# A change to a kernel

A Trainium2 kernel in raw Bass. Each change is traced through the code before it is run; then its result is given, and at the end why.

## The inputs

From the reference program:

~~~python
D_MODEL = 1024
BATCH = 1
SEQ = 512
DEPTH = 2
N_MIXERS = 4
HEAD_DIM = 64
ROPE_THETA = 10000.0
NORM_EPS = 1e-6
PLE_DIM = 256
Q_BLOCK = 128
NEG_INF = -1e30
DIFF_HEADS = D_MODEL // (2 * HEAD_DIM)
DIFF_VDIM = 2 * HEAD_DIM
DIFF_IN = 4 * DIFF_HEADS * HEAD_DIM + DIFF_HEADS * DIFF_VDIM
DIFF_OUT = DIFF_HEADS * DIFF_VDIM
DIFF_LAMBDA_STD = 0.1
NSA_HEADS = D_MODEL // HEAD_DIM
NSA_GROUPS = 4
NSA_CMP_LEN = 32
NSA_CMP_STRIDE = 16
NSA_CMP_HIDDEN = 128
NSA_SLC_BLOCK = 64
NSA_TOPN = 16
NSA_N_LOCAL = 2
NSA_WINDOW = 512
NSA_Q_CHUNK = 16
NSA_FORCE_BONUS = 1e4
NSA_IN = NSA_HEADS * HEAD_DIM + 6 * NSA_GROUPS * HEAD_DIM + 3 * NSA_HEADS
NSA_OUT = NSA_HEADS * HEAD_DIM
MOBA_HEADS = D_MODEL // HEAD_DIM
MOBA_BLOCK = 256
MOBA_TOPK = 3
MOBA_Q_CHUNK = 8
MOBA_IN = 3 * MOBA_HEADS * HEAD_DIM
MOBA_OUT = MOBA_HEADS * HEAD_DIM
DIL_PATTERNS = ((128, 1), (512, 4), (2048, 16))
DIL_HEADS = 8
DIL_Q_BLOCK = 64
DIL_IN = len(DIL_PATTERNS) * 3 * DIL_HEADS * HEAD_DIM
~~~

The reference program's inputs, by name, type and shape:

~~~text
x: float32 [1, 512, 1024]
p: float32 [2, 1, 512, 256]
positions: int32 [1, 512]
norm_gains: float32 [2, 4, 1024]
ple_norm_g: float32 [2, 1024]
ple_gate_w: float32 [2, 1024, 1024]
ple_proj_w: float32 [2, 256, 1024]
ffn_w_up: float32 [2, 1024, 5632]
ffn_conv_w: float32 [2, 3, 5632]
ffn_conv_b: float32 [2, 5632]
ffn_w_down: float32 [2, 2816, 1024]
diff_w_in: float32 [1, 1024, 3072]
diff_w_out: float32 [1, 1024, 1024]
diff_lam_q1: float32 [1, 64]
diff_lam_k1: float32 [1, 64]
diff_lam_q2: float32 [1, 64]
diff_lam_k2: float32 [1, 64]
diff_subln_g: float32 [1, 128]
nsa_w_in: float32 [1, 1024, 2608]
nsa_w_out: float32 [1, 1024, 1024]
nsa_ck_pos: float32 [1, 32, 64]
nsa_ck_w1: float32 [1, 32, 64, 128]
nsa_ck_w2: float32 [1, 128, 64]
nsa_cv_pos: float32 [1, 32, 64]
nsa_cv_w1: float32 [1, 32, 64, 128]
nsa_cv_w2: float32 [1, 128, 64]
moba_w_in: float32 [0, 1024, 3072]
moba_w_out: float32 [0, 1024, 1024]
dil_w_in: float32 [0, 1024, 4608]
dil_w_out: float32 [0, 512, 1024]
~~~

## The kernel

This version passes the check below. Parts that the changes do not touch are left out, as marked.

~~~python
from contextlib import ExitStack, contextmanager
import math
import numpy as np
import concourse.bass as bass
import concourse.mybir as mybir
F32 = mybir.dt.float32
F32R = mybir.dt.float32r
BF16 = mybir.dt.bfloat16
I32 = mybir.dt.int32
ALU = mybir.AluOpType
ACT = mybir.ActivationFunctionType
AX = mybir.AxisListType
P = 128
SEQ = 512
D = 1024
TT = SEQ // P
KT = D // P
HEAD = 64
HALF = D // 2
# ... lines 20 to 27 left out
GROUPS = 4
GHEADS = D // HEAD // GROUPS
ORDER = (0, 3, 1, 2)
DEEP = 3
CMP_LEN = 32
CMP_STRIDE = 16
N_CMP = (SEQ - CMP_LEN) // CMP_STRIDE + 1
N_PAD = 32
# ... lines 36 to 41 left out
PARTS = 4
# ... lines 43 to 59 left out
class Chain:
    def __init__(self, engine, sem):
        self.engine, self.sem, self.base, self.n = engine, sem, 0, 0
    def step(self, ins):
        ins.then_inc(self.sem, 1)
        self.n += 1
# ... lines 66 to 68 left out
    def wait(self, last):
        self.engine.wait_ge(self.sem, self.base + self.n - last)
    @contextmanager
    def loop(self, start, end, per):
        before = self.base + self.n
# ... lines 74 to 78 left out
def trunk(nc, x_in, w_in, const_in, gain_in, conv_in, subln_in, lam_in, pos_in, pT_in, w1_in,
          cpos_in, w2_in, out):
    ctx = ExitStack()
    with ctx:
# ... lines 83 to 85 left out
        nT_hi = sb("nT_hi", [P, KT, SEQ], F32R)
        nT_lo = sb("nT_lo", [P, KT, SEQ], F32R)
# ... lines 88 to 90 left out
        cosT = sb("cosT", [P, SEQ])
        sinT = sb("sinT", [P, SEQ])
# ... lines 93 to 107 left out
        y0 = sb("y0", [P, TT, HALF])
        nm = sb("nm", [P, TT, 2])
        sums = sb("sums", [P, 2, TT, 2])
# ... lines 111 to 114 left out
        cst = sb("cst", [P, 3, TT * GHEADS])
        def overlay(*parts):
            with ExitStack() as on:
                return [sb(*part, on=on) for part in parts]
        const, pos_i, ang, turn, xn0, red, lam_v, lam_p = overlay(
            ("const", [P, C_ALL], F32), ("pos_i", [P, SEQ], I32), ("ang", [P, SEQ], F32),
            ("turn", [P, SEQ], F32), ("xn0", [P, TT, D], F32), ("red", [P, SEQ], F32), ("lam_v", [P, 4, HEAD], F32), ("lam_p", [P, 2, HEAD], F32))
        (V, oT0_hi, oT0_lo, qT0, qT1, kT0, kT1, sh, t1, pr, amix, pT, o_raw, o_nrm, o_sq) = overlay(
            ("V", [P, TT, D], F32), ("oT0_hi", [P, KT, SEQ], F32R), ("oT0_lo", [P, KT, SEQ], F32R),
            ("qT0", [P, SEQ], F32), ("qT1", [P, SEQ], F32), ("kT0", [P, SEQ], F32), ("kT1", [P, SEQ], F32),
            ("sh", [P, SEQ], F32), ("t1", [P, SEQ], F32),
            ("pr", [P, 2, SEQ], F32), ("amix", [P, 2, SEQ], F32), ("pT", [P, 2, SEQ], F32),
            ("o_raw", [P, TT, P], F32), ("o_nrm", [P, TT, P], F32), ("o_sq", [P, TT, P], F32))
        qT, kT = [qT0, qT1], [kT0, kT1]
        hT_hi, hT_lo = overlay(("hT_hi", [P, FT, SEQ], F32R), ("hT_lo", [P, FT, SEQ], F32R))
        room = ("xn", [P, D], F32)
        xn, pe_raw, pe_hi, pe_lo, sg = overlay(
# ... lines 132 to 156 stand in the diff
        A, B = [banks_a[:, n, :] for n in range(4)], [banks_b[:, n, :] for n in range(4)]
        names = """
        x_in0 x_in1 x_in2 x_in3 consts_in gain_in gpost_in conv_in lamv_in pos_in sub_in
        w_in0 w_in1 w_in2 w_in3 w_hi_done w_lo_done units_done tile_done
        consts_ready rope_in rope_tab lam_sum lam_exp lam_ready
        std_done xn_done xT_done nhi_done nlo_done x_updated
        ysq_done y0_done ystd_done xfirst_done v_done
        qrope_done krope_done scores_done negmax_done probs_done mix_done mixT_done ovar_done orinv_done pT_done pv_done
# ... lines 165 to 174 stand in the diff
        S = {n: ctx.enter_context(nc.semaphore(n)) for n in names}
        block = ctx.enter_context(nc.Block())
        def tok(t):
# ... lines 178 to 183 stand in the diff
            if q == 0:
                return ((A[0], A[1]), (A[2], A[3]), (B[0], B[1]), (B[2], B[3]))[t]
            return (B[2], B[3]) if t == TT - 1 else (B[0], B[1])
        def normed(q, t):
            return xn0[:, t, :] if q == 0 else xn[:, :]
        @block.sync
        def _(sp):
# ... lines 191 to 194 left out
            with sp.Fori(1, UNITS // RAW) as i:
                for r in range(RAW):
                    sp.wait_ge(S["w_lo_done"], i * (PARTS * RAW) + PARTS * (r + 1 - RAW))
                    sp.dma_start(w_raw[r][:, :], w_in[bass.ds(i * RAW + r, 1), :, :].rearrange("a p n -> (a p) n"))\
# ... lines 199 to 207 left out
        def _(pool):
            chain = Chain(pool, S["chain_pool"])
            link = chain.link
            for n, c in enumerate((-0.5, 1.5)):
                link(pool.memset(coef[:, n, :], c))
            def low(k, slot, u1, parts=range(PARTS)):
                pool.wait_ge(S["w_hi_done"], u1)
                for part in parts:
                    cols = slice(part * D // PARTS, (part + 1) * D // PARTS)
                    pool.tensor_tensor(w_lo[slot][:, cols], w_raw[k % RAW][:, cols], w_hi[slot][:, cols].bitcast(F32),
                                       ALU.subtract).then_inc(S["w_lo_done"], 1)
# ... lines 219 to 225 left out
            def o_normed(h):
# ... lines 227 to 229 left out
                for n in range(NEWTON):
                    link(pool.tensor_tensor(e, y, y, ALU.mult))
                    link(pool.tensor_tensor(e, e, v, ALU.mult))
                    link(pool.tensor_tensor(e, e, coef[:, 1, :], ALU.add))
                    last = pool.tensor_tensor(y, y, e, ALU.mult)
                    if n < NEWTON - 1:
                        link(last)
                last.then_inc(S["orinv_done"], 1)
# ... lines 238 to 253 left out
            def weigh(g, n):
                m, c, k = sequence[n]
                qt = ORDER[k]
                width = (qt + 1) * P
                pool.wait_ge(S["gstat_done"], 16 * g + n + 1)
                for j in range(2):
                    cols = gp[:, n % DEEP, j, 0:width]
                    gate = gates[:, qt, bass.ds(12 * g + (3 * (2 * m + j) + 1 + c), 1)]
                    pool.tensor_scalar(cols, cols, grec[:, n % 4, j:j + 1], gate, ALU.mult, ALU.mult)\
                        .then_inc(S["gnorm_done"], 1)
# ... lines 264 to 274 left out
        def _(act):
            chain = Chain(act, S["chain_act"])
            link = chain.link
            def signal(ins, name, value):
                ins.then_inc(S[name], 1)
                act.wait_ge(S[name], value)
            def w_high(u, i=0, per=0):
# ... lines 282 to 286 left out
                act.activation(w_hi[u % RING][:, :], w_raw[u % RAW][:, :], ACT.Copy).then_inc(S["w_hi_done"], 1)
# ... lines 288 to 357 left out
            def mlp(layer, name):
                U = PLAN[name]
                def pair(i, p, peeled):
# ... lines 361 to 462 left out
            def exps(h, p, qt):
                for c in range(2):
# ... lines 465 to 469 left out
                    signal(act.activation((scores, pr[:, qt % 2, 0:n])[c], scores, ACT.Exp,
                                          bias=nm[:, qt, c:c + 1],
                                          accum_out=sums[:, p, qt, c:c + 1]),
# ... lines 473 to 490 left out
            def head(h, p, first=False, keys=True, queries=True, i=0, per=0, u=0):
# ... lines 492 to 502 left out
                if not first:
# ... lines 504 to 511 left out
            head(0, 0, first=True, u=UH + 3)
            with chain.loop(0, (DIFF_HEADS - 4) // 2, 2) as i:
# ... lines 514 to 528 left out
            for dst, src in ((w1k[:, :, :], w1_in[0, :, :, :]), (w1v[:, :, :], w1_in[1, :, :, :]), (w2[:, :, :], w2_in),
                             (KR[:, :, GROUPS, :], cpos_in[0, :, :, :]), (VR[:, :, GROUPS, :], cpos_in[1, :, :, :])):
                act.dma_start(dst, src).then_inc(S["cmpw_in"], 16)
            gains(4, None)
            for g in range(GROUPS):
                w_high(PLAN["cmp"] + RING + g)
                for odd in range(2):
                    act.activation(VR[side(odd), :, g, :], by_token(A[g][HEAD:P, :], odd), ACT.Copy)\
                        .then_inc(S["shifted_done"], 1)
            w_high(PLAN["cmp"] + RING + GROUPS)
            act.wait_ge(S["units_done"], PLAN["branch"] + 1)
            signal(act.activation(gT[:, :], B[2], ACT.Sigmoid), "gsig_done", 1)
            act.wait_ge(S["pad_ready"], 1)
            for n, (kv, dst) in enumerate(((1, hid_v), (0, hid_k))):
                act.wait_ge(S["hid_done"], n + 1)
                link(act.activation(cbias[:, kv:kv + 1], A[kv][:, GROUPS * N_CMP:GROUPS * N_CMP + 1], ACT.Copy))
                signal(act.activation(dst[:, :, 0:N_CMP], A[kv][:, 0:GROUPS * N_CMP].rearrange("p (g n) -> p g n", g=GROUPS),
                                      ACT.Gelu_apprx_tanh, bias=cbias[:, kv:kv + 1]), "gelc_done", n + 1)
            act.wait_ge(S["gatesT_done"], 1)
            link(act.activation(gates[:, :, :], A[3].rearrange("p (t n) -> p t n", t=TT)[:, :, 0:3 * D // HEAD],
                                ACT.Copy))
            act.wait_ge(S["kv_done"], 2)
            for m in range(2):
                chain.step(act.activation(kcmp[side(m), :, :], A[2][0:HEAD, 0:P].rearrange("p (g n) -> p g n", g=GROUPS),
                                          ACT.Copy))
# ... lines 554 to 588 stand in the diff
                        signal(act.activation(Q[2 * n + m][side(m), :], B[n][side(m), :], ACT.Copy), "ghi_done",
# ... lines 590 to 596 stand in the diff
                w_high(u + 2, i, per)
                act.wait_ge(S["groupkv_done"], 3 * g + 3)
                for c in range(2):
                    signal(act.activation(Kh[side(c), c, :], B[2][side(c), :], ACT.Copy), "ghi_done", 8 * g + 4 + c + 1)
                for c in range(2):
                    signal(act.activation(Kh[side(1 - c), c, :], Kh[side(c), c, :].bitcast(F32), ACT.Copy), "ghi_done",
                           8 * g + 6 + c + 1)
                act.wait_ge(S["glo_done"], 6 * g + 6)
                for c in range(2):
                    signal(act.activation(Kl[side(1 - c), c, :], Kl[side(c), c, :].bitcast(F32), ACT.Copy), "gkx_done",
# ... lines 607 to 637 stand in the diff
            output_norm(3, 4, "down1", FT, 5)
            embed(1, None, 5)
        @block.vector
        def _(dve):
            chain = Chain(dve, S["chain_dve"])
            link = chain.link
            def signal(ins, name, value):
                ins.then_inc(S[name], 1)
                dve.wait_ge(S[name], value)
            def prepare(q, t):
                if t == 0:
                    dve.wait_ge(S["gain_in"], 16 * (q + 1))
                elif q:
# ... lines 651 to 653 left out
                for half in range(2):
                    cols = slice(HALF * half, HALF * half + HALF)
                    dve.scalar_tensor_tensor(normed(q, t)[:, cols], x[:, t, cols], rinv[:, t:t + 1], g_pre[:, cols],
                                             ALU.mult, ALU.mult).then_inc(S["xn_done"], 1)
            def nT_low(q, t):
                for b, bank in enumerate(xT_banks(q, t)):
                    dve.wait_ge(S["nhi_done"], 8 * q + 2 * t + b + 1)
                    signal(dve.tensor_tensor(nT_lo[:, 4 * b:4 * b + 4, tok(t)],
                                             bank.rearrange("p (k n) -> p k n", k=4),
                                             nT_hi[:, 4 * b:4 * b + 4, tok(t)].bitcast(F32), ALU.subtract),
                           "nlo_done", 8 * q + 2 * t + b + 1)
            def output_norm(r, phase, name, n, q):
                U = PLAN[name]
                dve.wait_ge(S["gpost_in"], 16 * (r + 1))
                for t in range(TT):
                    dve.wait_ge(S["ysq_done"], 4 * r + t + 1)
                    signal(dve.tensor_tensor(y0[:, t, :], B[t], g_post[:, 0:HALF], ALU.mult), "y0_done", 4 * r + t + 1)
                def update(t):
# ... lines 672 to 674 left out
                    dve.scalar_tensor_tensor(x[:, t, 0:HALF], y0[:, t, :], scale, x[:, t, 0:HALF], ALU.mult, ALU.add)\
                        .then_inc(S["xfirst_done"], 1)
                    link(dve.scalar_tensor_tensor(A[t], A[t], scale, g_post[:, HALF:D], ALU.mult, ALU.mult))
                    signal(dve.tensor_tensor(x[:, t, HALF:D], x[:, t, HALF:D], A[t], ALU.add), "x_updated",
# ... lines 679 to 697 left out
            def mlp(layer, name):
                def pair(i, p):
                    j = 2 * i + p
                    def taps(v, dst, bank):
# ... lines 702 to 705 left out
                        last = dve.scalar_tensor_tensor(dst[:, 2:SEQ], bank[:, 0:SEQ - 2], conv[:, bass.ds(4 * f, 1)],
# ... lines 707 to 783 left out
            def maxima(qt, b, scores, negmax, step):
                n = (qt + 1) * P
                dve.wait_ge(S[scores], 2 * step + 2)
# ... lines 787 to 800 left out
            def o_variance(h, p):
# ... lines 802 to 809 left out
                signal(dve.tensor_scalar(y, y, -1.0, float(0x5F3759DF), ALU.mult, ALU.add), "ovar_done", h + 1)
            def oT_low(h):
                dve.wait_ge(S["oThi_done"], h + 1)
                signal(dve.scalar_tensor_tensor(
                    oT0_lo[:, bass.ds(h, 1), :].rearrange("p a n -> p (a n)"), A[2][:, :], subg[:, :],
                    oT0_hi[:, bass.ds(h, 1), :].rearrange("p a n -> p (a n)").bitcast(F32), ALU.mult, ALU.subtract),
# ... lines 816 to 820 left out
            def head(h, p, first=False, keys=True, queries=True):
# ... lines 822 to 825 left out
                if not first:
# ... lines 827 to 833 left out
                if not first:
# ... lines 835 to 840 left out
            head(0, 0, first=True)
            with chain.loop(0, (DIFF_HEADS - 4) // 2, 2 * (12 + 3 + 3 + 5)) as i:
# ... lines 843 to 852 left out
            for g in range(GROUPS):
                dve.wait_ge(S["units_done"], PLAN["cmp"] + g + 1)
                bank = A[g][0:HEAD, :]
                link(dve.tensor_tensor(kt1[:, :], bank, sinT[0:HEAD, :], ALU.mult))
                chain.step(dve.tensor_tensor(bank, bank, cosT[0:HEAD, :], ALU.mult))
                link(dve.stream_shuffle(ksh[:, :], kt1[:, :], [(n + 16) % 32 for n in range(32)]))
                for odd in range(2):
# ... lines 860 to 873 stand in the diff
                U = PLAN["group"]
                flat = "p t h n -> p (t h) n"
                def over_heads(mask):
# ... lines 877 to 886 stand in the diff
                    signal(dve.reciprocal(grec[:, n % 4, :], grec[:, n % 4, :]), "gstat_done", 16 * g + n + 1)
# ... lines 888 to 895 stand in the diff
                            signal(dve.tensor_tensor(Q[2 * n + m][side(1 - m), :], B[n][side(m), :],
                                                     Q[2 * n + m][side(m), :].bitcast(F32), ALU.subtract), "glo_done",
                                   6 * g + 2 * n + m + 1)
                    if n == 1 and first:
                        dve.wait_ge(S["kchi_done"], 1)
                        dve.tensor_tensor(kc[:, :, 1, :], kcmp[:, :, :], kc[:, :, 0, :].bitcast(F32), ALU.subtract)\
                            .then_inc(S["kclo_done"], 1)
                        dve.wait_ge(S["cm_in"], 16)
                        link(dve.tensor_scalar(cm[:, 1, :], cm[:, 0, :], -MASKED, MASKED, ALU.mult, ALU.add))
                for c in range(2):
                    dve.wait_ge(S["ghi_done"], 8 * g + 4 + c + 1)
                    dve.tensor_tensor(Kl[side(c), c, :], B[2][side(c), :], Kh[side(c), c, :].bitcast(F32),
                                      ALU.subtract).then_inc(S["glo_done"], 1)
                dve.wait_ge(S["csc_done"], g + 1)
                for m in range(2):
                    ts_ = slice(2 * m, 2 * m + 2)
                    both = A[m].rearrange("p (t h b n) -> p t h b n", t=2, h=GHEADS, b=2)
                    for b, other in ((1, over_heads(cm[:, 1, :])[:, ts_]), (0, sc[:, ts_, :, :])):
                        link(dve.tensor_tensor(sc[:, ts_, :, :], both[:, :, :, b, :], other, ALU.add))
                link(dve.tensor_reduce(cst[:, 0, :], sc[:, :, :, :].rearrange(flat), AX.X, ALU.max))
                signal(dve.tensor_tensor(sc[:, :, :, :].rearrange(flat), sc[:, :, :, :].rearrange(flat),
                                         cst[:, 0, :].unsqueeze(2).broadcast_to([P, TT * GHEADS, N_PAD]), ALU.subtract),
                       "cexp_in", g + 1)
                gmaxima(0)
                dve.wait_ge(S["cexp_done"], g + 1)
                signal(dve.tensor_tensor(pc[:, :, :, :], pc[:, :, :, :], over_heads(cm[:, 0, :]), ALU.mult),
                       "cm_done", g + 1)
                link(dve.tensor_reduce(cst[:, 1, :], pc[:, :, :, :].rearrange(flat), AX.X, ALU.add))
                link(dve.tensor_scalar(cst[:, 1, :], cst[:, 1, :], 1e-30, None, ALU.max))
                link(dve.reciprocal(cst[:, 2, :], cst[:, 1, :]))
                of_heads = cst[:, 2, :].rearrange("p (t h) -> p t h", t=TT)
                link(dve.tensor_tensor(
                    of_heads, of_heads,
                    gates[:, :, bass.ds(12 * g, 12)].rearrange("p t (h b) -> p t h b", b=3)[:, :, :, 0], ALU.mult))
# ... lines 930 to 951 stand in the diff
            embed(1, None, 5)
        @block.tensor
        def _(pe):
            def weights(u):
                pe.wait_ge(S["w_lo_done"], u * PARTS)
            def transpose(dst, src):
                return pe.matmul(dst, src, ident[:, :], start=True, stop=True, is_transpose=True)
            def transposes(q, t):
                if q and t < TT - 1:
                    pe.wait_ge(S["nlo_done"], 8 * q + 2 * t)
                for b, bank in enumerate(xT_banks(q, t)):
                    pe.wait_ge(S["xn_done"], 8 * q + 2 * t + b + 1)
                    for k in range(4):
                        m = transpose(bank[:, k * P:(k + 1) * P], normed(q, t)[:, (4 * b + k) * P:(4 * b + k + 1) * P])
                    m.then_inc(S["xT_done"], 1)
            def features(bank, slot, rhs_hi, rhs_lo, part=None, cols=slice(0, SEQ), passes=None):
# ... lines 968 to 972 left out
                for k, pas in steps:
                    w = (w_hi, w_hi, w_lo)[pas][slot]
                    r = (rhs_hi, rhs_lo, rhs_hi)[pas]
                    m = pe.matmul(bank[:, cols], w[:, k * P:(k + 1) * P], r[:, k, cols], start=(k, pas) == (0, 0),
                                  stop=(k, pas) == (KT - 1, 2))
                return m
            def tokens(bank, slot, c, lhs_hi, lhs_lo, kk, t, n_k, passes=range(3)):
                for pas in passes:
                    w = (w_hi, w_lo, w_hi)[pas][slot]
                    a = (lhs_hi, lhs_hi, lhs_lo)[pas]
                    m = pe.matmul(bank[:, :], a[:, kk, tok(t)], w[:, c * HALF:(c + 1) * HALF],
# ... lines 984 to 997 left out
            def by_tile(U, units, banks, lhs_hi, lhs_lo, n_k, within, at, free=None):
# ... lines 999 to 1029 left out
            def feature_part(U):
                return lambda n, m, passes: features(A[n], (U + n) % RING, nT_hi, nT_lo,
                                                     cols=slice(256 * m, 256 * m + 256), passes=passes)
# ... lines 1033 to 1103 left out
            def scores(h, p, qt):
# ... lines 1105 to 1107 left out
                for c in range(2):
                    rows = slice(HEAD * c, HEAD * c + HEAD)
# ... lines 1110 to 1172 left out
            head(0, 0, first=True)
# ... lines 1174 to 1190 left out
            features(B[2], U % RING, nT_hi, nT_lo).then_inc(S["units_done"], 1)
            pe.wait_ge(S["shifted_done"], 2 * GROUPS)
            pe.wait_ge(S["cmpw_in"], 80)
            for kv, w1, Z in ((1, w1v, VR), (0, w1k, KR)):
                pe.wait_ge(S["kr_done"], 4 if kv else 2 * GROUPS)
                for m in range(CMP_LEN // 2):
                    at = m // (CMP_STRIDE // 2)
                    ins = pe.matmul(A[kv][:, 0:(GROUPS + 1) * N_CMP], w1[:, m, :],
                                    Z[:, m % (CMP_STRIDE // 2), :, at:at + N_CMP],
                                    start=m == 0, stop=m == CMP_LEN // 2 - 1)
                ins.then_inc(S["hid_done"], 1)
            pe.wait_ge(S["gsig_done"], 1)
            pe.wait_ge(S["pad_ready"], 1)
            for t in range(TT):
                m = transpose(A[3][:, tok(t)], gT[:, tok(t)])
            m.then_inc(S["gatesT_done"], 1)
            def compressed_kv():
                pe.wait_ge(S["gelc_done"], 2)
                pe.matmul(A[2][0:HEAD, 0:P], w2[:, 0, :], hid_k[:, :, :].rearrange("p g n -> p (g n)"), start=True,
                          stop=True).then_inc(S["kv_done"], 1)
                for g in range(GROUPS):
                    m = pe.matmul(A[2][0:N_PAD, P + HEAD * g:P + HEAD * g + HEAD], hid_v[:, g, :], w2[:, 1, :],
                                  start=True, stop=True)
                m.then_inc(S["kv_done"], 1)
            def group(g, first):
# ... lines 1216 to 1225 stand in the diff
                            m = pe.matmul(A[t // 2][:, n * 2 * N_PAD:(n + 1) * 2 * N_PAD], Q[h][:, tok(t)],
                                          kc[:, bass.ds(g, 1), :, :].rearrange("p a b n -> p (a b n)"), start=True,
                                          stop=True)
                    m.then_inc(S["csc_done"], 1)
                def cturn():
                    pe.wait_ge(S["cp_done"], g + 1)
                    for t in range(TT):
                        m = transpose(A[3][:, tok(t)], pc[:, t, :, :].rearrange("p h n -> p (h n)"))
                    m.then_inc(S["cpT_done"], 1)
                def vturn():
                    pe.wait_ge(S["vT_done"], g + 1)
                    for t in range(TT):
# ... lines 1238 to 1247 stand in the diff
                    width = (qt + 1) * P
                    if n == 0:
                        pe.wait_ge(S["ghi_done"], 8 * g + 8)
                        pe.wait_ge(S["gkx_done"], 2 * g + 2)
                    elif n > 1:
                        pe.wait_ge(S["gprobs_done"], 32 * g + 2 * (n - 1))
                    for j in range(2):
                        for K in (Kh, Kl):
                            pe.matmul(B[2 * (n % 2) + j][:, 0:width], Q[2 * m + j][:, tok(qt)], K[:, c, 0:width],
                                      start=K is Kh, stop=False)
# ... lines 1258 to 1284 stand in the diff
                    weights(4 * g + (U + n + 1))
                    features(B[n], (U + n) % RING, nT_hi, nT_lo).then_inc(S["units_done"], 1)
                    if n == 0 and first:
                        compressed_kv()
                    if n == 2:
                        compressed_scores()
                weights(4 * g + (U + 4))
                for part in range(2):
                    features(A[2], (U + 3) % RING, nT_hi, nT_lo, part)
                gscores(0)
                features(A[2], (U + 3) % RING, nT_hi, nT_lo, 2).then_inc(S["units_done"], 1)
# ... lines 1296 to 1311 stand in the diff
                if n == 3:
                    pe.wait_ge(S["goTlo_done"], 2 * GROUPS)
            output(PLAN["out1"], 8, 4, oT1_hi, oT1_lo, KT, 2, last_pairs)
            mlp(1, "up1", 4)
            down(1, "down1", 5, 3)
            embed(1, None, 5)
# ... lines 1318 to 1323 left out
def rotary(w):
    k, n = w.shape
    return w.reshape(k, n // HEAD, 2, 2, 16).transpose(0, 1, 3, 2, 4).reshape(k, n)
def pack(i):
    H = 2 * DIFF_HEADS * HEAD
# ... lines 1329 to 1333 left out
    kv = GROUPS * HEAD
    at = D + kv * np.arange(7)
    part = {n: nw[:, at[j]:at[j + 1]] for j, n in enumerate(("kc", "vc", "ks", "vs", "kw", "vw"))}
    for n in ("kc", "ks", "kw"):
        part[n] = rotary(part[n])
    pair = lambda a, b, g: np.concatenate([part[a][:, g * HEAD:(g + 1) * HEAD], part[b][:, g * HEAD:(g + 1) * HEAD]], 1)
    for layer in range(LAYERS):
        if layer == 1:
            units += [by_features(pair("kc", "vc", g)) for g in range(GROUPS)]
            wide = np.zeros((D, P), np.float32)
            wide[:, :3 * D // HEAD] = nw[:, at[6]:]
            units.append(by_features(wide))
            nq = by_features(rotary(nw[:, :D]))
            for g in range(GROUPS):
                units += [nq[2 * g:2 * g + 2], by_features(pair("ks", "kw", g)), by_features(pair("vs", "vw", g))]
# ... lines 1349 to 1355 left out
def constants():
    c = np.zeros((P, C_ALL), np.float32)
    row = np.arange(P) % HEAD
    freq = 16 * (row // 32) + row % 16
    c[:, C_INV] = np.float32(THETA) ** (-(2 * freq).astype(np.float32) / np.float32(HEAD))
# ... lines 1361 to 1364 left out
    last = np.arange(N_PAD) * CMP_STRIDE + CMP_LEN - 1
# ... lines 1366 to 1402 left out
~~~

## The check

Each version is built for the chip and then run in the instruction-level simulator with its race detector on. The run must end, and the outputs must be finite and agree with the reference within bounds. A version can fail by a data race, a semaphore race, a deadlock, NaN or inf, wrong values, a read of memory that it has not written, or a refusal by the build. The simulator fills memory that was never written with NaN and refuses most reads of bytes that still belong to an earlier tile.

## Change 1, to the kernel above

~~~diff
--- before.py
+++ after.py
@@ -132,25 +132,29 @@
             room, ("pe_raw", [P, 2, SEQ], F32), ("pe_hi", [P, 2, SEQ], F32R), ("pe_lo", [P, 2, SEQ], F32R),
             ("sg", [P, TT, HALF], F32))
         keep1 = [("oT1_hi", [P, KT, SEQ], F32R), ("oT1_lo", [P, KT, SEQ], F32R),
-                 ("kcmp", [P, GROUPS, N_PAD], F32), ("kc", [P, GROUPS, 2, N_PAD], F32R), ("Vblk", [P, GROUPS, GHEADS * HEAD], F32),
+                 ("kcmp", [P, GROUPS, N_PAD], F32), ("kc", [P, GROUPS, 2, N_PAD], F32R), ("Vc", [P, GROUPS, 2 * HEAD], F32R),
                  ("gates", [P, TT, 3 * D // HEAD], F32)]
-        (_, oT1_hi, oT1_lo, kcmp, kc, Vblk, gates, w1k, w1v, KR, VR, hid_k, hid_v, w2, cbias, gT, ksh, kt1) = overlay(
+        (_, oT1_hi, oT1_lo, kcmp, kc, Vc, gates, w1k, w1v, KR, VR, hid_k, hid_v, w2, cbias, gT, ksh, kt1) = overlay(
             ("room_cmp", *room[1:]), *keep1, ("w1k", [P, CMP_LEN // 2, CMP_HIDDEN], F32), ("w1v", [P, CMP_LEN // 2, CMP_HIDDEN], F32),
             ("KR", [P, CMP_STRIDE // 2, GROUPS + 1, N_PAD], F32), ("VR", [P, CMP_STRIDE // 2, GROUPS + 1, N_PAD], F32),
             ("hid_k", [P, GROUPS, N_PAD], F32), ("hid_v", [P, GROUPS, N_PAD], F32),
             ("w2", [P, 2, HEAD], F32), ("cbias", [P, 2], F32), ("gT", [P, SEQ], F32),
             ("ksh", [HEAD, SEQ], F32), ("kt1", [HEAD, SEQ], F32))
-        (_, _, _, _, _, _, _, cm, Vg, Kh, Kl, Q0, Q1, Q2, Q3, gp, gpT, sc, pc, pcT, gsum, grec) = overlay(
+        (_, _, _, _, _, _, _, cm, Vs, Kh, Kl, Q0, Q1, Q2, Q3, gp, gpT_hi, gpT_lo, pcT_hi, pcT_lo, gsum, grec) = overlay(
             ("room_group", *room[1:]), *[("again_" + n, s, d) for n, s, d in keep1],
-            ("cm", [P, 2, TT * N_PAD], F32), ("Vg", [P, TT, P], F32),
+            ("cm", [P, 2, TT * N_PAD], F32), ("Vs", [P, TT, 2, 2 * HEAD], F32R),
             ("Kh", [P, 2, SEQ], F32R), ("Kl", [P, 2, SEQ], F32R),
             ("Q0", [P, SEQ], F32R), ("Q1", [P, SEQ], F32R), ("Q2", [P, SEQ], F32R), ("Q3", [P, SEQ], F32R),
-            ("gp", [P, DEEP, 2, SEQ], F32), ("gpT", [P, 2, 2, SEQ], F32),
-            ("sc", [P, TT, GHEADS, N_PAD], F32), ("pc", [P, TT, GHEADS, N_PAD], F32),
-            ("pcT", [P, TT, P], F32), ("gsum", [P, 4, 2], F32), ("grec", [P, 4, 2], F32))
+            ("gp", [P, DEEP, 2, SEQ], F32), ("gpT_hi", [P, DEEP, SEQ], F32R), ("gpT_lo", [P, DEEP, SEQ], F32R),
+            ("pcT_hi", [P, SEQ], F32R), ("pcT_lo", [P, SEQ], F32R), ("gsum", [P, 4, 2], F32), ("grec", [P, 4, 2], F32))
         Q = [Q0, Q1, Q2, Q3]
-        vT = y0[:, 0, :]
+        vT, oT = y0[:, 0, :], y0[:, 1, :]
+        sc, pc = [y0[:, n, :].rearrange("p (t h n) -> p t h n", t=TT, h=GHEADS) for n in (2, 3)]
         sequence = [(m, c, k) for m in range(2) for c in range(2) for k in range(TT)]
+        chunks = [(n, kb, min(2, ORDER[k] + 1 - kb)) for n, (m, c, k) in enumerate(sequence)
+                  for kb in range(0, ORDER[k] + 1, 2)]
+        CHUNKS = len(chunks)
+        chunks_of = [[i for i in range(CHUNKS) if chunks[i][0] == n] for n in range(len(sequence))]
         gsh, gt1 = xn[:, 0:SEQ], xn[:, SEQ:2 * SEQ]
         banks_a = ctx.enter_context(nc.psum_tensor("banks_a", [P, 4, 512], F32))
         banks_b = ctx.enter_context(nc.psum_tensor("banks_b", [P, 4, 512], F32))
@@ -165,10 +169,10 @@
         oraw_done onrm_done oT_done oThi_done oTlo_done
         aff_done gateconv_done conv_done gelu_done h_done hhi_done hlo_done
         ple_in pehi_done pelo_done sig_done xhalf_done
-        cmpw_in kr_done shifted_done gsig_done gatesT_done hid_done gelc_done kv_done kvc_done kchi_done kclo_done pad_ready cm_in
-        groupkv_done ghi_done glo_done gkx_done vT_done vTt_done vg_done
-        csc_done cexp_in cexp_done cm_done cp_done cpT_done cpTc_done
-        gscores_done gnegmax_done gprobs_done gstat_done gnorm_done gT_done gpTa_done gpTv_done gpv_done
+        cmpw_in kr_done shifted_done gsig_done gatesT_done hid_done gelc_done kv_done kvc_done vclo_done kchi_done kclo_done pad_ready cm_in
+        groupkv_done ghi_done glo_done gkx_done vT_done vTt_done vshi_done vslo_done
+        csc_done cexp_in cexp_done cm_done cp_done cpT_done cpThi_done cpTlo_done
+        gscores_done gnegmax_done gprobs_done gstat_done gnorm_done gT_done gpThi_done gpTlo_done gpv_done gspill_done gfold_done
         goThi_done goTlo_done
         out_done chain_act chain_dve chain_pool
         """.split()
@@ -178,6 +182,10 @@
             return slice(t * P, (t + 1) * P)
         def side(m):
             return slice(m * HEAD, (m + 1) * HEAD)
+        def of_half(cols):
+            return cols.rearrange("p (b t q) -> p b t q", b=2, t=2)
+        def of_head(rows, j):
+            return banks_a[rows, 0:2, :].rearrange("p b (t j q) -> p j b t q", t=2, j=2)[:, j]
         def by_token(cols, odd):
             return cols.rearrange("p (n j o) -> p o j n", j=CMP_STRIDE // 2, o=2)[:, odd, :, :]
         def xT_banks(q, t):
@@ -554,35 +562,43 @@
             chain.wait(0)
             signal(act.activation(kc[:, :, 0, :], kcmp[:, :, :], ACT.Copy), "kchi_done", 1)
             for h in range(GHEADS):
-                signal(act.activation(Vblk[32 * h:32 * h + 32, :, HEAD * h:HEAD * h + HEAD],
+                signal(act.activation(Vc[N_PAD * h:N_PAD * h + N_PAD, :, 0:HEAD],
                                       A[2][0:N_PAD, P:P + GROUPS * HEAD].rearrange("p (g n) -> p g n", g=GROUPS),
                                       ACT.Copy), "kvc_done", h + 1)
+            act.wait_ge(S["vclo_done"], 1)
+            for h in range(1, GHEADS):
+                signal(act.activation(Vc[N_PAD * h:N_PAD * h + N_PAD, :, HEAD:2 * HEAD],
+                                      Vc[0:N_PAD, :, HEAD:2 * HEAD].bitcast(F32), ACT.Copy), "kvc_done", GHEADS + h)
             act.dma_start(cm[:, 0, :], const_in[:, C_CMP:C_ALL]).then_inc(S["cm_in"], 16)
-            def goT_high(pair, m):
-                act.wait_ge(S["gpv_done"], 8 * pair + 8)
-                signal(act.activation(oT1_hi[:, bass.ds(pair, 1), :].rearrange("p a n -> p (a n)"),
-                                      A[m], ACT.Copy), "goThi_done", pair + 1)
+            def spill(pair):
+                act.wait_ge(S["gpv_done"], (CHUNKS // 2) * pair + CHUNKS // 2)
+                for j in range(2):
+                    signal(act.activation(of_half(oT[side(j), :]), of_head(side(1), j), ACT.Copy), "gspill_done",
+                           2 * pair + j + 1)
+            def goT_high(pair):
+                act.wait_ge(S["gfold_done"], 2 * pair + 2)
+                signal(act.activation(oT1_hi[:, bass.ds(pair, 1), :].rearrange("p a n -> p (a n)"), oT, ACT.Copy),
+                       "goThi_done", pair + 1)
             def group(g, first, i=0, u=0, per=0):
-                def gexps(n):
+                def gexps(n, j):
                     m, c, k = sequence[n]
                     qt = ORDER[k]
                     width = (qt + 1) * P
-                    for j in range(2):
-                        act.wait_ge(S["gnegmax_done"], 16 * g + n + 1)
-                        if n >= DEEP:
-                            act.wait_ge(S["gT_done"], 32 * g + 2 * (n - DEEP + 1))
-                        elif not first:
-                            act.wait_ge(S["gT_done"], 32 * g)
-                        signal(act.activation(gp[:, n % DEEP, j, 0:width], B[2 * (n % 2) + j][:, 0:width], ACT.Exp,
-                                              bias=nm[:, qt, j:j + 1], accum_out=gsum[:, n % 4, j:j + 1]),
-                               "gprobs_done", 32 * g + (2 * n + j + 1))
-                def gp_turned(n):
-                    width = (ORDER[sequence[n][2]] + 1) * P
-                    act.wait_ge(S["gT_done"], 32 * g + (2 * n + 1))
-                    if not (first and n < 2):
-                        act.wait_ge(S["gpv_done"], 16 * g + (n - 1))
-                    signal(act.activation(gpT[:, n % 2, 0, 0:width], A[2][:, 0:width], ACT.Copy), "gpTa_done",
-                           16 * g + n + 1)
+                    act.wait_ge(S["gnegmax_done"], 16 * g + n + 1)
+                    if n >= DEEP:
+                        act.wait_ge(S["gT_done"], CHUNKS * g + (chunks_of[n - DEEP][-1] + 1))
+                    elif not first:
+                        act.wait_ge(S["gT_done"], CHUNKS * g)
+                    signal(act.activation(gp[:, n % DEEP, j, 0:width], B[2 * (n % 2) + j][:, 0:width], ACT.Exp,
+                                          bias=nm[:, qt, j:j + 1], accum_out=gsum[:, n % 4, j:j + 1]),
+                           "gprobs_done", 32 * g + (2 * n + j + 1))
+                def gpT_high(i):
+                    width = 2 * P * chunks[i][2]
+                    act.wait_ge(S["gT_done"], CHUNKS * g + (i + 1))
+                    if not (first and i < DEEP):
+                        act.wait_ge(S["gpv_done"], CHUNKS * g + (i + 1 - DEEP))
+                    signal(act.activation(gpT_hi[:, i % DEEP, 0:width], A[2 + i % 2][:, 0:width], ACT.Copy),
+                           "gpThi_done", CHUNKS * g + (i + 1))
                 def query_high(n):
                     act.wait_ge(S["groupkv_done"], 3 * g + 1 + n)
                     for m in range(2):
@@ -590,7 +606,7 @@
                                8 * g + 2 * n + m + 1)
                 w_high(u, i, per)
                 if not first:
-                    goT_high(2 * g - 1, 1)
+                    goT_high(2 * g - 1)
                 query_high(0)
                 w_high(u + 1, i, per)
                 query_high(1)
@@ -607,31 +623,36 @@
                            2 * g + c + 1)
                 act.wait_ge(S["cexp_in"], g + 1)
                 signal(act.activation(pc[:, :, :, :], sc[:, :, :, :], ACT.Exp), "cexp_done", g + 1)
-                gexps(0)
+                for j in range(2):
+                    gexps(0, j)
                 act.wait_ge(S["units_done"], PLAN["group"] + 4 * g + 4)
                 signal(act.activation(vT, A[2], ACT.Copy), "vT_done", g + 1)
-                gexps(1)
                 act.wait_ge(S["cpT_done"], g + 1)
-                signal(act.activation(pcT[:, :, :], A[3].rearrange("p (t n) -> p t n", t=TT), ACT.Copy),
-                       "cpTc_done", g + 1)
+                signal(act.activation(pcT_hi[:, :], A[3], ACT.Copy), "cpThi_done", g + 1)
                 act.wait_ge(S["vTt_done"], g + 1)
-                signal(act.activation(Vg[:, :, :], A[2].rearrange("p (t n) -> p t n", t=TT), ACT.Copy),
-                       "vg_done", g + 1)
-                gexps(2)
+                signal(act.activation(Vs[:, :, :, 0:HEAD], A[2].rearrange("p (t c d) -> p t c d", t=TT, c=2), ACT.Copy),
+                       "vshi_done", g + 1)
+                for j in range(2):
+                    gexps(1, j)
                 for n in range(len(sequence)):
-                    gp_turned(n)
-                    if n + DEEP < len(sequence):
-                        gexps(n + DEEP)
+                    for j in range(2):
+                        if j < len(chunks_of[n]):
+                            gpT_high(chunks_of[n][j])
+                        if n + 2 < len(sequence):
+                            gexps(n + 2, j)
+                        if j == 0 and n == 9:
+                            spill(2 * g)
                     if n == 1:
                         w_high(u + 3, i, per)
-                    if n == 9:
-                        goT_high(2 * g, 0)
+                    if n == 10:
+                        goT_high(2 * g)
+                spill(2 * g + 1)
             UG = PLAN["group"] + RING
             group(0, True, u=UG)
             with chain.loop(1, GROUPS, 0) as g:
                 group(g, False, i=g, u=UG, per=4)
             w_high(PLAN["out1"] + RING)
-            goT_high(2 * GROUPS - 1, 1)
+            goT_high(2 * GROUPS - 1)
             output_norm(2, 3, "out1", 8, 4, asked=1)
             gains(5, 3)
             mlp(1, "up1")
@@ -860,14 +881,17 @@
                     signal(dve.tensor_tensor(KR[side(odd), :, g, :], by_token(bank, odd), by_token(ksh[:, :], odd),
                                              ALU.subtract), "kr_done", 2 * g + odd + 1)
                 if g == 0:
-                    for pad in (hid_k[:, :, N_CMP:N_PAD], hid_v[:, :, N_CMP:N_PAD]):
-                        chain.step(dve.memset(pad, 0.0))
+                    chain.step(dve.memset(hid_k[:, :, N_CMP:N_PAD], 0.0))
                     chain.wait(0)
-                    signal(dve.memset(Vblk[:, :, :], 0.0), "pad_ready", 1)
-            def goT_low(pair, m):
+                    signal(dve.memset(hid_v[:, :, N_CMP:N_PAD], 0.0), "pad_ready", 1)
+            def fold(pair):
+                for j in range(2):
+                    dve.wait_ge(S["gspill_done"], 2 * pair + j + 1)
+                    dve.tensor_tensor(of_half(oT[side(j), :]), of_head(side(0), j), of_half(oT[side(j), :]), ALU.add)                        .then_inc(S["gfold_done"], 1)
+            def goT_low(pair):
                 dve.wait_ge(S["goThi_done"], pair + 1)
                 signal(dve.tensor_tensor(
-                    oT1_lo[:, bass.ds(pair, 1), :].rearrange("p a n -> p (a n)"), A[m],
+                    oT1_lo[:, bass.ds(pair, 1), :].rearrange("p a n -> p (a n)"), oT,
                     oT1_hi[:, bass.ds(pair, 1), :].rearrange("p a n -> p (a n)").bitcast(F32), ALU.subtract),
                     "goTlo_done", pair + 1)
             def group(g, first):
@@ -877,10 +901,12 @@
                     return mask.rearrange("p (t n) -> p t n", t=TT).unsqueeze(2).broadcast_to([P, TT, GHEADS, N_PAD])
                 def gmaxima(n):
                     maxima(ORDER[sequence[n][2]], 2 * (n % 2), "gscores_done", "gnegmax_done", 16 * g + n)
-                def gp_turned(n):
-                    width = (ORDER[sequence[n][2]] + 1) * P
-                    dve.wait_ge(S["gT_done"], 32 * g + (2 * n + 2))
-                    signal(dve.tensor_copy(gpT[:, n % 2, 1, 0:width], A[3][:, 0:width]), "gpTv_done", 16 * g + n + 1)
+                def gpT_low(i):
+                    width = 2 * P * chunks[i][2]
+                    dve.wait_ge(S["gpThi_done"], CHUNKS * g + (i + 1))
+                    signal(dve.tensor_tensor(gpT_lo[:, i % DEEP, 0:width], A[2 + i % 2][:, 0:width],
+                                             gpT_hi[:, i % DEEP, 0:width].bitcast(F32), ALU.subtract), "gpTlo_done",
+                           CHUNKS * g + (i + 1))
                 def inverse_sums(n):
                     dve.wait_ge(S["gprobs_done"], 32 * g + (2 * n + 2))
                     link(dve.tensor_scalar(grec[:, n % 4, :], gsum[:, n % 4, :], 1e-30, None, ALU.max))
@@ -888,8 +914,13 @@
                 for n in range(3):
                     dve.wait_ge(S["units_done"], U + 4 * g + (n + 1))
                     rope_in_bank(B[n], B[n], "groupkv_done", 3 * g + n + 1, (gt1, gsh), (SCALE, SCALE, 1.0)[n])
+                    if n == 0 and first:
+                        dve.wait_ge(S["kvc_done"], GHEADS)
+                        signal(dve.tensor_tensor(Vc[0:N_PAD, :, HEAD:2 * HEAD],
+                                                 A[2][0:N_PAD, P:P + GROUPS * HEAD].rearrange("p (g n) -> p g n", g=GROUPS),
+                                                 Vc[0:N_PAD, :, 0:HEAD].bitcast(F32), ALU.subtract), "vclo_done", 1)
                     if n == 0 and not first:
-                        goT_low(2 * g - 1, 1)
+                        goT_low(2 * g - 1)
                     if n < 2:
                         for m in range(2):
                             dve.wait_ge(S["ghi_done"], 8 * g + 2 * n + m + 1)
@@ -930,22 +961,33 @@
                 signal(dve.tensor_tensor(pc[:, :, :, :].rearrange(flat), pc[:, :, :, :].rearrange(flat),
                                          cst[:, 2, :].unsqueeze(2).broadcast_to([P, TT * GHEADS, N_PAD]), ALU.mult),
                        "cp_done", g + 1)
+                dve.wait_ge(S["cpThi_done"], g + 1)
+                signal(dve.tensor_tensor(pcT_lo[:, :], A[3], pcT_hi[:, :].bitcast(F32), ALU.subtract), "cpTlo_done", g + 1)
+                dve.wait_ge(S["vshi_done"], g + 1)
+                signal(dve.tensor_tensor(Vs[:, :, :, HEAD:2 * HEAD], A[2].rearrange("p (t c d) -> p t c d", t=TT, c=2),
+                                         Vs[:, :, :, 0:HEAD].bitcast(F32), ALU.subtract), "vslo_done", g + 1)
+                gmaxima(1)
                 inverse_sums(0)
-                gmaxima(1)
+                gmaxima(2)
                 inverse_sums(1)
-                gmaxima(2)
                 for n in range(len(sequence)):
-                    gp_turned(n)
-                    if n + DEEP - 1 < len(sequence):
-                        inverse_sums(n + DEEP - 1)
-                    if n + DEEP < len(sequence):
-                        gmaxima(n + DEEP)
-                    if n == 9:
-                        goT_low(2 * g, 0)
+                    for j in range(2):
+                        if j < len(chunks_of[n]):
+                            gpT_low(chunks_of[n][j])
+                        if j == 0:
+                            if n == 9:
+                                fold(2 * g)
+                            if n + DEEP < len(sequence):
+                                gmaxima(n + DEEP)
+                    if n + 2 < len(sequence):
+                        inverse_sums(n + 2)
+                    if n == 11:
+                        goT_low(2 * g)
+                fold(2 * g + 1)
             group(0, True)
             with chain.loop(1, GROUPS, 3 * 3 + 4 + 1 + 3 + 1 + 4 * TT) as g:
                 group(g, False)
-            goT_low(2 * GROUPS - 1, 1)
+            goT_low(2 * GROUPS - 1)
             output_norm(2, 3, "out1", 8, 4)
             mlp(1, "up1")
             output_norm(3, 4, "down1", FT, 5)
@@ -1216,10 +1258,10 @@
                 def compressed_scores():
                     pe.wait_ge(S["glo_done"], 6 * g + 4)
                     if first:
-                        pe.wait_ge(S["kvc_done"], GHEADS)
+                        pe.wait_ge(S["kvc_done"], 2 * GHEADS - 1)
                         pe.wait_ge(S["kclo_done"], 1)
                     else:
-                        pe.wait_ge(S["goTlo_done"], 2 * g)
+                        pe.wait_ge(S["gfold_done"], 4 * g)
                     for t in range(TT):
                         for h in range(GHEADS):
                             n = (t % 2) * GHEADS + h
@@ -1238,10 +1280,16 @@
                         m = transpose(A[2][:, tok(t)], vT[:, tok(t)])
                     m.then_inc(S["vTt_done"], 1)
                 def cvalues(m):
-                    pe.wait_ge(S["cpTc_done"], g + 1)
-                    pe.matmul(A[m], Vblk[:, bass.ds(g, 1), 2 * HEAD * m:2 * HEAD * m + 2 * HEAD]
-                              .rearrange("p a n -> p (a n)"), pcT[:, :, :].rearrange("p t n -> p (t n)"), start=True,
-                              stop=False)
+                    pe.wait_ge(S["cpTlo_done"], g + 1)
+                    if m:
+                        pe.wait_ge(S["gfold_done"], 4 * g + 2)
+                    for t in range(2):
+                        bank = A[t].rearrange("p (t j q) -> p j t q", t=2, j=2)
+                        cols = slice(2 * P * t, 2 * P * t + 2 * P)
+                        for j in range(2):
+                            rows = slice(N_PAD * (2 * m + j), N_PAD * (2 * m + j) + N_PAD)
+                            pe.matmul(bank[:, j], Vc[rows, g, :], pcT_hi[rows, cols], start=True, stop=False)
+                            pe.matmul(bank[0:HEAD, j], Vc[rows, g, 0:HEAD], pcT_lo[rows, cols], start=False, stop=False)
                 def gscores(n):
                     m, c, k = sequence[n]
                     qt = ORDER[k]
@@ -1258,27 +1306,32 @@
                     for j in range(2):
                         pe.matmul(B[2 * (n % 2) + j][:, width - P:width], ident_b[:, :], causal_b[:, :], start=False,
                                   stop=True).then_inc(S["gscores_done"], 1)
-                def gturn(n):
-                    pe.wait_ge(S["gnorm_done"], 32 * g + 2 * n + 2)
-                    if n:
-                        pe.wait_ge(S["gpTa_done"], 16 * g + n)
-                        pe.wait_ge(S["gpTv_done"], 16 * g + n)
+                def gturn(i):
+                    n, kb0, kbs = chunks[i]
+                    if kb0 == 0:
+                        pe.wait_ge(S["gnorm_done"], 32 * g + 2 * n + 2)
+                    if i >= 2:
+                        pe.wait_ge(S["gpTlo_done"], CHUNKS * g + (i - 1))
                     else:
-                        pe.wait_ge(S["vg_done"], g + 1)
-                    for j in range(2):
-                        for kb in range(ORDER[sequence[n][2]] + 1):
-                            m = transpose(A[2 + j][:, kb * P:(kb + 1) * P], gp[:, n % DEEP, j, kb * P:(kb + 1) * P])
-                        m.then_inc(S["gT_done"], 1)
-                def gvalues(n):
+                        pe.wait_ge(S[("vslo_done", "cpTlo_done")[i]], g + 1)
+                    for kb in range(kbs):
+                        for j in range(2):
+                            m = transpose(A[2 + i % 2][:, (2 * kb + j) * P:(2 * kb + j + 1) * P],
+                                          gp[:, n % DEEP, j, (kb0 + kb) * P:(kb0 + kb + 1) * P])
+                    m.then_inc(S["gT_done"], 1)
+                def gvalues(i):
+                    n, kb0, kbs = chunks[i]
                     m, c, k = sequence[n]
                     qt = ORDER[k]
-                    pe.wait_ge(S["gpTa_done"], 16 * g + n + 1)
-                    pe.wait_ge(S["gpTv_done"], 16 * g + n + 1)
-                    for kb in range(qt + 1):
-                        for j in range(2):
-                            ins = pe.matmul(A[m][side(j), tok(qt)], Vg[:, kb, side(c)],
-                                            gpT[:, n % 2, j, kb * P:(kb + 1) * P], start=False,
-                                            stop=c == 1 and k == TT - 1 and kb == qt)
+                    pe.wait_ge(S["gpTlo_done"], CHUNKS * g + (i + 1))
+                    cols = slice(2 * P * (qt % 2), 2 * P * (qt % 2) + 2 * P)
+                    for kb in range(kbs):
+                        at = slice(2 * P * kb, 2 * P * kb + 2 * P)
+                        last = c == 1 and kb0 + kb == qt
+                        pe.matmul(A[qt // 2][:, cols], Vs[:, kb0 + kb, c, :], gpT_hi[:, i % DEEP, at], start=False,
+                                  stop=last)
+                        ins = pe.matmul(A[qt // 2][0:HEAD, cols], Vs[:, kb0 + kb, c, 0:HEAD], gpT_lo[:, i % DEEP, at],
+                                        start=False, stop=last)
                     ins.then_inc(S["gpv_done"], 1)
                 U = PLAN["group"]
                 for n in range(3):
@@ -1296,16 +1349,17 @@
                 gscores(1)
                 cturn()
                 vturn()
-                cvalues(0)
-                cvalues(1)
                 gscores(2)
-                for n in range(len(sequence)):
-                    gturn(n)
-                    if n + DEEP < len(sequence):
-                        gscores(n + DEEP)
-                    if n:
-                        gvalues(n - 1)
-                gvalues(len(sequence) - 1)
+                for i in range(CHUNKS + 2):
+                    if i < CHUNKS:
+                        gturn(i)
+                        n = chunks[i][0]
+                        if i == chunks_of[n][-1] and n + DEEP < len(sequence):
+                            gscores(n + DEEP)
+                    if i in (2, 2 + CHUNKS // 2):
+                        cvalues(i // 12)
+                    if i >= 2:
+                        gvalues(i - 2)
             for g in range(GROUPS):
                 group(g, g == 0)
             def last_pairs(n):
~~~

### Trace

1. Hunks in order.
 - Buffers: `Vblk` becomes `Vc`; `Vg` becomes `Vs`; `gpT` and `pcT` split into hi/lo; `sc` and `pc` move into `y0`; `oT` (also in `y0`), `chunks`, `CHUNKS` and `chunks_of` are new.
 - Semaphores: adds vclo, vshi, vslo, cpThi, cpTlo, gpThi, gpTlo, gspill and gfold.
 - Views: `of_half`, `of_head` (over banks A[0] and A[1]).
 - ACT: fills `Vc`; adds `spill`; changes `goT_high`; `gexps` per j; adds `gpT_high`.
 - DVE: `hid_v` memset carries `pad_ready`; adds `fold`, `gpT_low` and the low parts of `Vc`, `pcT` and `Vs`.
 - PE: `compressed_scores` waits, `cvalues`, `gturn`, `gvalues`, and the loop over `CHUNKS + 2`.

2. Chunk numbers. ORDER (0,3,1,2) gives 1, 2, 1, 2 chunks, so 6 per (m, c) and CHUNKS = 24. `chunks_of` is [0], [1,2], [3], [4,5], ..., n=9 gives [13,14], n=15 gives [22,23]. The first pair ends at chunk 11, which matches `CHUNKS // 2` = 12. `i // 12` is 0 at i=2 and 1 at i=14.

3. `Vc` fill. ACT writes four hi copies (kvc 4). DVE waits for 4 and writes `Vc[0:N_PAD, :, HEAD:]` (vclo 1). ACT then copies to h=1..3, so kvc reaches 7 = 2*GHEADS-1, the value PE waits for. Does ACT blocking on vclo starve PE? DVE needs group unit 0. The cmp and branch plans have five units together, so `w_high(PLAN["cmp"] + RING + GROUPS)` already covers group+3 with a ring of 4. There is no cycle.

4. Do the new operands fit their engines? `spill` moves PSUM rows 64..127 into SBUF rows at 0 or 64. `fold` has one PSUM and one SBUF input, and the Trainium skill's page on VectorE ties only SBUF inputs to a common quadrant. All free patterns have at most three dims. While ACT reads rows 64..127 for j=1, DVE may read rows 0..63 for j=0. These are different quadrants, so they do not collide.

5. Deadlock, first trips. PE `gscores(2)` needs gprobs 2 from `gexps(0)`, which precedes the vT work on ACT. DVE does pcT_lo, Vs lo, `gmaxima(1)`, `inverse_sums(0)`, `gmaxima(2)`, `inverse_sums(1)`. `gturn(0)` needs gnorm 2 and vslo. `gscores(3)` needs gprobs 4 from `gexps(1)`. `gturn(2)` needs gpTlo 1. `gscores(4)` needs gprobs 6 from `gexps(2)`, issued at ACT n=0. `gturn(3)` needs gnorm 6, which `weigh` gives on Pool after `inverse_sums(2)` at DVE n=0. Each is supplied earlier.

6. Middle trip. ACT at n=9 runs `gpT_high(13)`, `gexps(11, 0)`, then `spill(2g)`, waiting for gpv 12. `gvalues(11)` runs at i=13 and supplies it. DVE at n=9 runs `gpT_low(13)`, then `fold`. PE at i=14 runs `gturn(14)` (gpTlo 13), `gscores(12)` (gprobs 22, from `gexps(10)` at ACT n=8), then `cvalues(1)` waiting for gfold 4g+2. All of these resolve.

7. Last trip. `gvalues(23)` gives gpv 24 and releases `spill(2g+1)`. Could that overwrite `oT` before `goT_low(2g)` reads it? `goT_low` at DVE n=11 completes before `gpT_low(23)`, which gates gpv 24, so no. The next group's `compressed_scores` waits for gfold 4g before it overwrites A[0] and A[1].

8. Slot reuse. `gpT_high(i)` waits for gpv i-2. For i=3 that is gpv 1, the last reader of slot 0. DVE follows through gpThi. In a new group i=0 waits for 24g-2, and slot 0's last user was chunk 21, gpv 22. `gp` slot n%3 waits for the last chunk of n-3. A[2] and A[3] alternate under gpTlo i-1. The first two uses are closed by vslo and cpTlo.

9. DVE chain count. `inverse_sums` runs for 0, 1 and 2..15, still 16 links = `4 * TT`. The other in-loop additions use `signal` or `then_inc` without `link`, so 37 per pass holds. The dropped `chain.step` lies outside the loop.

10. Layout. `gvalues` writes `A[qt // 2]`, columns 256*(qt%2)+128*j+q. `of_head` reads bank b, t, j, q and writes `oT` at 256b+128t+q. This agrees. Rows 0..63 hold hi*hi plus hi*lo, and rows 64..127 hold V_lo*hi; `fold` sums them.

11. Do the compressed values survive as the seed of this sum? `cvalues(0)`, t=0, bank A[0]:
 - j=0: `pe.matmul(bank[:, j], Vc[rows, g, :], pcT_hi[rows, cols], start=True, stop=False)` covers columns 0..127 and 256..383 of all 128 partitions. The lo matmul adds on rows 0..63.
 - j=1: the same line with `start=True` again covers columns 128..255 and 384..511 of the same bank and all four quadrants.
 The Trainium skill's page on PSUM states that a first_mm matmul clears the written bits over the whole 2 KiB bank in each quadrant written, not only over its own columns. After j=1 the bits of the j=0 columns are clear, while their data remains.

12. Next, `gvalues(0)`: qt=0, cols 0..255 of A[0], `start=False`. In columns 0..127 the bits are clear, so `Vs` times `gpT_hi` overwrites the compressed result. In columns 128..255 they are set, so it accumulates. Chunk 1 (qt=3) does the same in A[1], columns 256..383 against 384..511. For qt=1 and 2 the first value matmul also overwrites j=0. `cvalues(1)` repeats this for m=1. Does any later line restore the loss? `spill` and `fold` read only the banks and what `spill` copied from them into `oT`, and add no compressed term. Thus heads 0 and 2 of every group lose the gated compressed branch for every token. The old code used one `start=True` matmul over all of `A[m]`, so every bit was set.

13. The same `cvalues` lines put K=32 row tiles 0 and 32 (then 64 and 96) one after another into one bank. The skill's TensorE and PSUM pages say different row tiles may run concurrently and collide in a bank. Whether two such instructions overlap depends on timing, and nothing printed shows the race detector modelling it. This is a possible fault, not a certain one.

14. Weighing. Waits, slots and aliasing hold. The bit clearing in step 11 happens on every schedule and drops a finite, sizeable term from half the heads, leaving finite data. The row-tile overlap ranks second as only possible. The forecast is finite outputs that miss the reference.

Verdict before the run: it gives wrong values (chance of passing: 9 in 100).

### Result

The version failed with a data race.

~~~text
PsumBankConflict: PSUM bank conflict (core 0): PE WRITE(banks_a) and the earlier PE WRITE(banks_a) both use PSUM bank 0, partitions 0-31, and nothing orders them: the earlier instruction is PE instruction #3507 and engine PE is only synchronized with PE instructions through #3485. PSUM collision: two Tensor Engine matmuls from different row tiles (stationary operands at SBUF partitions 0 and 32, tiling mode 32x128) write the same PSUM bank quadrant (partitions 0-63 and 0-127) without ordering. The PE array runs different row tiles of one tiling mode concurrently; on trn2 this is NRT error 1004 (PSUM_COLLISION) at 4 or more fp32 columns per matmul and silently wrong sums at 1-2 columns.
Prior Instruction I-8861 :  PE Matmult out=[dt.float32@banks_a_set:[[2048, 64], [256, 2], [1, 128]]] in=[dt.float32r@pcT_lo_set:[[512, 32], [1, 256]], dt.float32r@Vc_set:[[512, 32], [1, 64]]] start_tensor_calc=False stop_tensor_calc=False tile_size=(32, 64) tile_position=(0, 0) 
Current Instruction I-8862 :  PE Matmult out=[dt.float32@banks_a_set+128:[[2048, 128], [256, 2], [1, 128]]] in=[dt.float32r@pcT_hi_set+16384:[[512, 32], [1, 256]], dt.float32r@Vc_set+16384:[[512, 32], [1, 128]]] start_tensor_calc=True stop_tensor_calc=False tile_size=(32, 128) tile_position=(32, 0) 
~~~

## Trying a fix

Step 13 found it: I-8861 is the low matmul of `cvalues(0)` at t=0, j=0, row tile 0; I-8862 is j=1's high one, row tile 32; both write bank 0. PE's last synchronization, #3485, precedes #3507. The repair also ends step 11's second `start=True`.

~~~diff
--- before.py
+++ after.py
@@ -172,5 +172,5 @@
         cmpw_in kr_done shifted_done gsig_done gatesT_done hid_done gelc_done kv_done kvc_done vclo_done kchi_done kclo_done pad_ready cm_in
         groupkv_done ghi_done glo_done gkx_done vT_done vTt_done vshi_done vslo_done
-        csc_done cexp_in cexp_done cm_done cp_done cpT_done cpThi_done cpTlo_done
+        csc_done cexp_in cexp_done cm_done cp_done cpT_done cpThi_done cpTlo_done cval_done
         gscores_done gnegmax_done gprobs_done gstat_done gnorm_done gT_done gpThi_done gpTlo_done gpv_done gspill_done gfold_done
         goThi_done goTlo_done
@@ -1284,11 +1284,16 @@
                     if m:
                         pe.wait_ge(S["gfold_done"], 4 * g + 2)
-                    for t in range(2):
-                        bank = A[t].rearrange("p (t j q) -> p j t q", t=2, j=2)
-                        cols = slice(2 * P * t, 2 * P * t + 2 * P)
-                        for j in range(2):
-                            rows = slice(N_PAD * (2 * m + j), N_PAD * (2 * m + j) + N_PAD)
-                            pe.matmul(bank[:, j], Vc[rows, g, :], pcT_hi[rows, cols], start=True, stop=False)
-                            pe.matmul(bank[0:HEAD, j], Vc[rows, g, 0:HEAD], pcT_lo[rows, cols], start=False, stop=False)
+                    for j in range(2):
+                        rows = slice(N_PAD * (2 * m + j), N_PAD * (2 * m + j) + N_PAD)
+                        if j:
+                            pe.wait_ge(S["cval_done"], 2 * g + m + 1)
+                        for t in range(2):
+                            bank = A[t].rearrange("p (t j q) -> p j t q", t=2, j=2)
+                            cols = slice(2 * P * t, 2 * P * t + 2 * P)
+                            pe.matmul(bank[:, j], Vc[rows, g, :], pcT_hi[rows, cols], start=j == 0, stop=False)
+                            ins = pe.matmul(bank[0:HEAD, j], Vc[rows, g, 0:HEAD], pcT_lo[rows, cols], start=False,
+                                            stop=False)
+                        if j == 0:
+                            ins.then_inc(S["cval_done"], 1)
                 def gscores(n):
                     m, c, k = sequence[n]
~~~

All j=0 matmuls now complete before the wait admits j=1, so two row tiles never meet unordered in a bank. The count is 2g+m+1, one increment per call. With `start` only at j=0, the j=1 columns have clear bits and overwrite, leaving every bit set for `gvalues`. `gfold_done` already orders `cvalues(1)` and the next group. One semaphore is added. The remaining risk is another race or a left-out line that the first stop hid. Chance of passing: 82 in 100.

The patched version stopped with an error in the simulator.

~~~text
RuntimeError: I-8955: start=False matmul into banks_a outside an open accumulation group in that PSUM bank (none started, already stopped, or the data belongs to another group): missing start=True?
~~~

### A second try, on top of the first

The race is gone; the first patch fell short of a fault that the race hid. PE instructions counted on from `cvalues(0)` put I-8955 likely in `gvalues(6)`, the first chunk with c=1, qt=0. There `last` is true, so the high matmul closes the group in all four quadrants of A[0], and the low one follows on rows 0 to 63 with `start=False`: already stopped. The change set this off with `stop=last` on both matmuls. The flag is also early: qt=1 still accumulates in A[0] after qt=0, and qt=2 in A[1] after qt=3. This repair is to stop each bank once, on its final matmul over all rows. The low matmul therefore goes first, without a stop, and the high one closes only at k=2 for A[0] and k=3 for A[1].

~~~diff
--- before.py
+++ after.py
@@ -1333,9 +1333,9 @@
                     for kb in range(kbs):
                         at = slice(2 * P * kb, 2 * P * kb + 2 * P)
-                        last = c == 1 and kb0 + kb == qt
-                        pe.matmul(A[qt // 2][:, cols], Vs[:, kb0 + kb, c, :], gpT_hi[:, i % DEEP, at], start=False,
-                                  stop=last)
-                        ins = pe.matmul(A[qt // 2][0:HEAD, cols], Vs[:, kb0 + kb, c, 0:HEAD], gpT_lo[:, i % DEEP, at],
-                                        start=False, stop=last)
+                        last = c == 1 and k >= 2 and kb0 + kb == qt
+                        pe.matmul(A[qt // 2][0:HEAD, cols], Vs[:, kb0 + kb, c, 0:HEAD], gpT_lo[:, i % DEEP, at],
+                                  start=False, stop=False)
+                        ins = pe.matmul(A[qt // 2][:, cols], Vs[:, kb0 + kb, c, :], gpT_hi[:, i % DEEP, at], start=False,
+                                        stop=last)
                     ins.then_inc(S["gpv_done"], 1)
                 U = PLAN["group"]
~~~

Every value matmul now falls inside the group that `cvalues` opened, and one full-height matmul closes each bank before `spill` reads it. `cvalues` has set all bits, so low before high still adds, and `gpv_done` sits on the matmul issued last. No wait or count changes. The replaced code likewise stopped only on the final tile's columns. What remains is a race or a wrong value later in the group that no run has yet reached. Chance of passing: 80 in 100.

The patched version passed the check.

The version passes with both patches. The run of the first patch shows the conflict gone; `start=j == 0` shared its patch, so step 11's part was not proven alone. The order swap and `k >= 2` were also tested only together. The wait of the first patch cures the collision. The second patch repairs no fault that a chip would meet: it brings the stops in line with the check's rule on open groups. Neither patch was run on a chip. "The replaced code likewise stopped" fits the kernel before the change. The failing code stopped each tile at c=1. The wait also orders j=1 in A[0] after j=0 in A[1], which the rule does not ask for.

## Why change 1 failed

The deciding rule is in the Trainium skill's PSUM page: matmuls from different row tiles of one tiling mode must not write one bank quadrant without ordering. PE queue order does not supply it, and disjoint columns do not help. Before the change `cvalues` issued one matmul per bank over all rows of `Vblk`, so it had no second row tile.

A chip would be harmed. Each output has 256 fp32 columns, and the PSUM page records error 1004 at four or more.

The second rule is the check's own: in this kernel a `start=False` matmul must fall in a group that is still open in its bank. The old value matmuls kept to it by stopping only at c=1, k=TT-1 and the last key block, where the two j wrote different quadrants. The PSUM page records that `last_mm` has no observable effect on trn2, so the misplaced stop by itself would not have changed sums on a chip.

The trace in hindsight. Step 13 went wrong. It found the exact lines and then rated them as only a possible fault: "Whether two such instructions overlap depends on timing, and nothing printed shows the race detector modelling it." The check printed before the run has the race detector on and fails a version for a data race. The printed loop has no wait between j=0 and j=1. A missing order is a failure however the timing falls, and it is met before any output is compared. Step 14 repeats the error: it says that the waits hold, ranks the overlap second, and forecasts finite outputs that miss the reference, where the run stopped at the missing wait.

Steps 11 and 12 name another fault, sound by the PSUM rule: the repeated `start=True` clears the written bits of the j=0 columns. It was never seen in a run, because the conflict stopped the version first and the first patch removed both. The patched version has one start per bank in each `cvalues` call, and j=1 overwrites where the bits are clear.

No step follows `stop=last` through `gvalues`. Step 10 adds up the high and low products but does not ask whether the low matmul still finds its group open.

Step 9's "37 per pass" is a miscount. `3 * 3 + 4 + 1 + 3 + 1 + 4 * TT` is 34.

To carry over. When matmuls use only some of the array's rows, list the row tile, PSUM bank and quadrants of each one issued between two waits. Different row tiles of one tiling mode that write one bank quadrant need a completion wait or an explicit drain between them, and only the first matmul in that bank quadrant may carry `start=True` if the earlier columns are to be accumulated onto later. List the stops as well: where several tiles share one `start=True`, `stop=True` belongs on the last matmul that accumulates in that bank quadrant, not on the last one of each tile or product.
